# A change to a kernel

A Trainium2 kernel in raw Bass. Each change is traced through the code before it is run; then its result is given, and at the end why.

## The inputs

From the reference program:

~~~python
D_MODEL = 1024
BATCH = 1
SEQ = 512
DEPTH = 1
MEM_LEN = 256
EPS = 1e-6
SSD_HEADS = 16
SSD_HEAD_DIM = 64
SSD_WIDTH = SSD_HEADS * SSD_HEAD_DIM
SSD_GROUPS = 4
SSD_STATE = 128
CONV_WIDTH = 4
SSD_CHUNK = 128
CONV_CH = SSD_WIDTH + 2 * SSD_GROUPS * SSD_STATE
DA_HEADS = 8
DA_HEAD_DIM = 64
DA_V_DIM = 2 * DA_HEAD_DIM
DA_WIDTH = DA_HEADS * DA_V_DIM
Q_BLOCK = 128
NUM_BUCKETS = 32
MAX_DISTANCE = 128
IN_SIZES = (SSD_WIDTH, CONV_CH, SSD_HEADS, DA_WIDTH, DA_WIDTH, DA_WIDTH)
IN_WIDTH = SSD_WIDTH + CONV_CH + SSD_HEADS + 3 * DA_WIDTH
MIX_WIDTH = SSD_WIDTH + DA_WIDTH
CROSS_HEADS = 4
CROSS_HEAD_DIM = D_MODEL // CROSS_HEADS
D_FF = 2816
N_ATTN_HEADS = 8
HEAD_DIM = 64
ATTN_WIDTH = N_ATTN_HEADS * HEAD_DIM
CONV_GROUPS = 8
CONV_WIDTH_2 = 512
CONV_K = 3
D_FF_2 = 4 * D_MODEL
PLE_DIM = 256
SPLIT_SIZES = (ATTN_WIDTH, ATTN_WIDTH, ATTN_WIDTH, CONV_WIDTH_2, CONV_WIDTH_2, CONV_WIDTH_2, D_MODEL, D_MODEL)
D_IN = sum(SPLIT_SIZES)
_drawn_inputs = setup_inputs
def setup_inputs(seed=0):
    out = dict(first_inputs(seed))
    for name, value in second_inputs(seed + 1).items():
        if name != "x":
            out[name + "_2"] = value
    return out
def setup_inputs(seed=0):
    import zlib
    import numpy as np
    out = dict(_drawn_inputs(seed))
    spreads = {}
    factors = {'norm_ffn1_w': 3.701,
     'conv_b': 5.553,
     'd_skip': 5.176,
     'ssd_norm_w': 3.892,
     'subln_w': 4.89,
     'norm_cross_w': 8.0,
     'norm_mem_w': 8.0,
     'norm_ffn2_w': 6.735,
     'g_ple_2': 23.659}
    for name, (base, spread) in spreads.items():
        noise = np.random.default_rng([zlib.crc32(name.encode()), seed]).standard_normal(out[name].shape)
        drawn = base * np.exp(spread * noise) if base else spread * noise
        out[name] = __import__('jax').numpy.asarray(drawn.astype(out[name].dtype))
    for name, factor in factors.items():
        out[name] = (out[name] * factor).astype(out[name].dtype)
    return out
~~~

## The kernel

This version passes the check below. Parts that the changes do not touch are left out, as marked.

~~~python
from contextlib import ExitStack
import numpy as np
import concourse.bass as bass
from concourse import mybir
F32 = mybir.dt.float32
F32R = mybir.dt.float32r
ALU = mybir.AluOpType
ACT = mybir.ActivationFunctionType
AX_X = mybir.AxisListType.X
ds = bass.ds
P = 128
S = 512
TT = S // P
D = 1024
DC = D // P
FF = 2816
FC = FF // P
ML = 256
MT = ML // P
UC = 8
UNIT = UC * P
LINE = 2048
RING = 4
# ... lines 24 to 26 left out
SH, SHD, SG, SN = 16, 64, 4, 128
GH = SH // SG
AH, AV = 8, 128
XH = 4
KH = 8
FF2 = 4096
HC = FF2 // P // 2
LAMBDA_INIT = 0.2
# ... lines 35 to 48 stand in the diff
_u = _t = 0
for _name, _n in STAGES:
    UNIT0[_name], TILE0[_name] = _u, _t
    _u += _n
    _t += TILES.get(_name, 0)
UNITS = _u
assert UNITS % RING == 0 and all(v % 2 == 0 for v in TILE0.values())
OPERANDS = ["load", "ffn1_out", "mix_attn", "co", "ffn2_out", "branch2", "post", "pmlp"]
# ... lines 57 to 67 left out
ROWS = {"dt_bias": 0, "a_log": 16, "d_skip": 32, "lambda_q1": 48, "lambda_k1": 112, "lambda_q2": 176,
        "lambda_k2": 240}
NROWS = 304
def build(nc, wstream, xT, memT, pT, cols_d, rows_d, wdt_d, relb_d, consts_d, onehot_d, pen_d, out):
    ctx = ExitStack()
    with ctx:
        sems = {}
        def sem(name):
            if name not in sems:
                sems[name] = ctx.enter_context(nc.semaphore(name))
            return sems[name]
# ... lines 79 to 103 left out
        gx_hi = fixed("gx_hi", [DC, S], F32R)
        gx_lo = fixed("gx_lo", [DC, S], F32R)
        w_raw = fixed("w_raw", [RING, UNIT])
        w_hi = fixed("w_hi", [RING, UNIT], F32R)
        w_lo = fixed("w_lo", [RING, UNIT], F32R)
# ... lines 109 to 115 left out
        m_root = fixed("m_root", [MT])
        m_rstd = fixed("m_rstd", [MT])
# ... lines 118 to 125 left out
        eps_col = fixed("eps_col", [1])
# ... lines 127 to 130 left out
        def at(name, kb, shape, dt=F32):
            off = REGION + int(kb * 1024)
            size = int(np.prod(shape)) * 4
            assert off + size <= REGION_END, (name, off + size - REGION_END)
            return nc.alloc_sbuf_tensor_at(name, [P] + shape, dt, offset=off)
        ident, tri_le, ones, flip, neg_ge, neg_ones, tri_lt = (consts[:, i * P:(i + 1) * P] for i in range(7))
# ... lines 137 to 143 left out
        def col(name, i):
            return cols[:, COLS[name] + i:COLS[name] + i + 1]
# ... lines 146 to 185 left out
        ys_hi = at("ys_hi", 16, [DC, S], F32R)
        ys_lo = at("ys_lo", 32, [DC, S], F32R)
# ... lines 188 to 191 left out
        def in_gx(name, kb, shape):
            assert kb * 1024 + int(np.prod(shape)) * 4 <= 2 * DC * S * 4
            return nc.alloc_sbuf_tensor_at(name, [P] + shape, F32, offset=GX_HI + int(kb * 1024))
# ... lines 195 to 203 left out
        lam = in_gx("lam", 31.75, [8])
        o_nrm = in_gx("o_nrm", 0, [2, S])
# ... lines 206 to 208 left out
        o_lo = at("o_lo", 64, [AH, S], F32R)
        relb = at("relb", 80, [AH])
# ... lines 211 to 229 stand in the diff
        cv_hi = at("cv_hi", 24, [4, S], F32R)
        cv_lo = at("cv_lo", 32, [4, S], F32R)
# ... lines 232 to 260 left out
        bank = [ctx.enter_context(nc.psum_tensor(f"bank{i}", [P, S], F32)) for i in range(8)]
        bias_r = nc.dram_tensor("bias_rows", (AH, BIAS_W + 1), F32, kind="Internal").ap()
        bias_t = nc.dram_tensor("bias_spread", (AH, P, BIAS_W + 1), F32, kind="Internal").ap()
        unit_raw = [sem(f"unit_raw{i}") for i in range(RING)]
        unit_hi = sem("unit_hi")
        unit_lo = sem("unit_lo")
        unit_done = sem("unit_done")
        tile_free = sem("tile_free")
# ... lines 269 to 271 left out
        def blocks(eng, n, body, peel=0):
            for i in range(peel):
                body(i)
            if n - peel == 1:
                body(n - 1)
            elif n > peel:
                with eng.Fori(peel, n) as i:
                    body(i)
        SIDE = 28
# ... lines 281 to 286 stand in the diff
            for s in range(RING):
                sp.dma_start(w_raw[:, s, :], wstream[s]).then_inc(unit_raw[s], 16)
            with sp.Fori(1, UNITS // RING) as r:
                for s in range(RING):
                    sp.wait_ge(unit_lo, r * RING + (s - RING + 1))
                    sp.dma_start(w_raw[:, s, :], wstream[ds(r * RING + s, 1)].rearrange("a p n -> (a p) n"))\
# ... lines 293 to 298 left out
        def _(pool):
            def split_unit(r, s):
                pool.wait_ge(unit_hi, r * RING + (s + 1))
                nc.gpsimd.tensor_tensor(w_lo[:, s, :], w_raw[:, s, :], w_hi[:, s, :].bitcast(F32),
                                        ALU.subtract).then_inc(unit_lo, 1)
# ... lines 304 to 324 left out
        def _(pe):
            def products(slot, blk, dst, rhs, first, last):
                hi = w_hi[:, slot, blk * P:(blk + 1) * P]
                lo = w_lo[:, slot, blk * P:(blk + 1) * P]
                nc.tensor.matmul(dst, hi, rhs[0], start=first, stop=False)
                nc.tensor.matmul(dst, hi, rhs[1], start=False, stop=False)
                return nc.tensor.matmul(dst, lo, rhs[0], start=False, stop=last)
            def tiles(stage, rhs, chunks, body, peel=0, ready=None, n=S, hooks=(), banks=2, together=1):
# ... lines 333 to 335 left out
                def block_of(i):
# ... lines 337 to 351 left out
                    for j in range(start, body):
                        T = TILE0[stage] + i * body + j
                        wait(pe, tile_free, T - banks + 1)
                        dst = bank[j % banks][:, 0:n]
                        for uu in range(per):
                            jj = j * per + uu
                            pe.wait_ge(unit_lo, UNIT0[stage] + i * (body * per) + (jj + 1))
                            kk = range(uu * UC, min(chunks, (uu + 1) * UC))
# ... lines 360 to 368 left out
            def token_group(stage, g, lhs, n_tiles, group, order_of=(2, 3, 4, 5), between=None):
                for u in range(4):
                    U = UNIT0[stage] + 4 * g + u
                    pe.wait_ge(unit_lo, U + 1)
                    for t in range(n_tiles):
                        if u == 0 and group:
                            pe.wait_ge(sem("token_free"), group - n_tiles + t + 1)
                        for b in range(2):
                            k = 2 * u + b
                            rh = w_hi[:, U % RING, b * S:(b + 1) * S]
                            rl = w_lo[:, U % RING, b * S:(b + 1) * S]
                            dst = bank[order_of[t]][:, :]
                            a = [m[:, k, t * P:(t + 1) * P] for m in lhs]
                            nc.tensor.matmul(dst, a[0], rh, start=(k == 0), stop=False, skip_group_check=True)
                            nc.tensor.matmul(dst, a[1], rh, start=False, stop=False, skip_group_check=True)
                            mm = nc.tensor.matmul(dst, a[0], rl, start=False, stop=(k == DC - 1),
                                                  skip_group_check=True)
                    mm.then_inc(unit_done, 1)
                    if between:
                        between(4 * g + u)
# ... lines 389 to 402 left out
                    pe.wait_ge(norm_sem("col"), norm_count("col", name, 1))
# ... lines 404 to 406 left out
                    mm.then_inc(norm_sem("row"), 1)
                    if stats == 2:
                        pe.wait_ge(norm_sem("ready"), norm_count("ready", name, 1))
# ... lines 410 to 413 left out
                        mm.then_inc(norm_sem("row"), 1)
# ... lines 415 to 430 left out
            tiles("xbc", gx, DC, 4, peel=1, ready=gx_ready("ffn1_out"), hooks=norm_hooks("n_mix", "ffn1_out"))
# ... lines 432 to 486 left out
            def q_half(n):
                c, half = n // 2, n % 2
                if half == 0:
                    pe.wait_ge(unit_lo, UNIT0["q"] + c + 1)
                    pe.wait_ge(tile_free, TILE0["q"] + c)
                for k in range(4 * half, 4 * half + 4):
                    mm = products((UNIT0["q"] + c) % RING, k, bank[0][:, :], gx(k), k == 0, k == DC - 1)
                if half == 1:
                    mm.then_inc(unit_done, 1)
# ... lines 496 to 498 left out
            pe.wait_ge(sem("token_free"), 8)
# ... lines 500 to 505 left out
            def turn_y(j):
                if j == 0:
                    pe.wait_ge(sem("y_norm"), TT * SG)
                wait(pe, sem("ys_lo"), j - 1)
                for t in range(TT):
                    mm = nc.tensor.transpose(bank[6 + j % 2][:, t * P:(t + 1) * P],
                                             z_tok[:, t, j * P:(j + 1) * P], ident)
                mm.then_inc(sem("ys_turned"), 1)
            pe.wait_ge(tile_free, TILE0["k"])
            tiles("k", gx, DC, 4)
            for g in range(2):
# ... lines 517 to 531 stand in the diff
                hp = slice(c * 64, c * 64 + 64)
                nc.tensor.matmul(bank[2 + n % 3][:, 0:(i + 1) * P], q_T[hp, h, i * P:(i + 1) * P],
                                 k_T[hp, h, 0:(i + 1) * P], start=True, stop=True).then_inc(sem("score"), 1)
# ... lines 535 to 546 left out
            def values(h):
# ... lines 548 to 551 left out
                for j in range(TT):
                    w = S - j * P
                    mm = nc.tensor.matmul(bank[0][:, j * P:S], v_tok[:, j, h * AV:(h + 1) * AV],
                                          w_T[:, off:off + w], start=(j == 0), stop=(j == TT - 1),
                                          skip_group_check=True)
                    off += w
                mm.then_inc(sem("o_mm"), 1)
            def head_stat(h):
                pe.wait_ge(sem("o_squared"), h + 1)
                for t in range(TT):
                    mm = nc.tensor.matmul(bank[7][:, 384 + h * TT + t:385 + h * TT + t], o_sq[:, t * P:(t + 1) * P],
                                          ones[:, 0:1], start=True, stop=True)
                mm.then_inc(sem("o_stat"), 1)
            for h in range(AH + 2):
# ... lines 566 to 587 stand in the diff
                for t in range(TT):
                    mm = nc.tensor.matmul(bank[4 + h % 4][:, t * P:(t + 1) * P],
                                          o_rstd[:, h * TT + t:h * TT + t + 1].to_broadcast([P, P]), ident,
# ... lines 591 to 594 left out
                if k + 4 < AH:
                    factor_row(k + 4)
            for h in range(4):
# ... lines 598 to 623 stand in the diff
                for e in range(2):
                    mm = nc.tensor.matmul(bank[2 + n % 3][:, 0:ML], qx_T[:, 2 * hd + e, i * P:(i + 1) * P],
                                          kx_T[:, 2 * hd + e, :], start=(e == 0), stop=(e == 1))
# ... lines 627 to 650 left out
                    x_values((n - 4) // TT)
            tiles("co", lambda k: (ox_hi[:, k, :], ox_lo[:, k, :]), DC, 4, peel=1,
# ... lines 653 to 659 stand in the diff
                pe.wait_ge(tile_free, TILE0["conv2"] + n)
                for k in range(DC):
                    mm = products((UNIT0["conv2"] + n) % RING, k, bank[1][:, :], gx(k), k == 0, k == DC - 1)
                mm.then_inc(unit_done, 1)
# ... lines 664 to 677 left out
            def stick_c(h):
                pe.wait_ge(sem("sp_masked"), h + 1)
                for j in (0, 1, 3, 2):
                    bk, o = place[j]
                    dst = bank[2 + 3 * (h % 2) + bk]
# ... lines 683 to 688 left out
            def stick_values(h):
# ... lines 690 to 693 left out
                for j in range(TT):
                    mm = nc.tensor.matmul(bank[0][rows_, j * P:S], v2_tok[:, j, h * 64:(h + 1) * 64],
                                          st(w_buf, h % 2, j), start=(j == 0), stop=(j == TT - 1),
                                          skip_group_check=True)
# ... lines 698 to 704 stand in the diff
                for n in side_tiles(h, 0):
                    side(n)
# ... lines 707 to 714 left out
            pe.wait_ge(tile_free, TILE0["branch2"])
            pe.wait_ge(sem("o2_lo"), 4)
            pe.wait_ge(sem("cv_lo"), 4)
            with pe.Fori(0, 2) as i:
                for j in range(4):
                    pe.wait_ge(unit_lo, UNIT0["branch2"] + i * 4 + (j + 1))
                    pe.wait_ge(tile_free, i * 8 + (TILE0["branch2"] + 2 * j - 2))
# ... lines 722 to 725 left out
                    mm.then_inc(unit_done, 1)
# ... lines 727 to 731 left out
            tiles("up_a", gx, DC, 4, peel=1, ready=gx_ready("post"),
                  hooks=norm_hooks("n_mlp", "post", together=3), banks=4, together=3)
            up = lambda k: (up_hi[:, k, :], up_lo[:, k, :])
            def up_ready(half):
                def f(k):
                    if k % UC == 0:
                        pe.wait_ge(sem("up_lo"), half * HC + k + UC)
                return f
            tiles("down_a", up, HC, 4, peel=1, ready=up_ready(0))
            pe.wait_ge(tile_free, TILE0["up_b"])
# ... lines 742 to 744 left out
            pe.wait_ge(tile_free, TILE0["proj2"])
# ... lines 746 to 760 left out
            tiles("ple2", gx, DC, 4, peel=1, ready=gx_ready("pmlp"),
                  hooks=norm_hooks("n_ple", "pmlp", together=3), banks=4, together=3)
        @block.scalar
        def _(act):
            chain = [0]
            def link(ins):
                chain[0] += 1
                ins.then_inc(sem("act_chain"), 1)
                act.wait_ge(sem("act_chain"), chain[0])
# ... lines 770 to 779 left out
            def ahead(stage, i, per_block, j):
                u = UNIT0[stage] + j + RING - 1
                if isinstance(i, int):
                    round_unit(u + i * per_block, u % RING)
                else:
                    round_unit((i * per_block + u, i * (per_block // RING * 16) + 16 * (u // RING + 1)), u % RING)
            def norm(name, stats=1, width=D):
                act.wait_ge(norm_sem("stat"), norm_count("stat", name, 1))
                if stats == 1:
                    ins = nc.scalar.activation(root_col[:, 0:TT], bank[7][:, 0:TT], ACT.Sqrt, bias=eps_col[:, :],
                                               scale=1.0 / width)
# ... lines 791 to 799 left out
            def residual_stage(stage, weight, per, body=4, peel=0, beside=None):
                def block_of(i):
                    for j in range(body):
                        for uu in range(per):
                            ahead(stage, i, body * per, j * per + uu)
                        m = i * body + j
                        next_operand(stage, weight, i, j, m, TILE0[stage] + m + 1, x, tile_free)
                        if beside:
                            beside(m)
                blocks(act, 8 // body, block_of, peel)
            def just_round(stage, per_block=4):
                def block_of(i):
                    for j in range(per_block):
                        ahead(stage, i, per_block, j)
                blocks(act, dict(STAGES)[stage] // per_block, block_of)
            def token_evac(stage, g, dst, scale, n_tiles, func, factor, between=None):
                act.wait_ge(*factor)
                for u in range(4):
                    ahead(stage, 0, 4, 4 * g + u)
                    if between:
                        between(4 * g + u)
                act.wait_ge(unit_done, UNIT0[stage] + 4 * g + 4)
                for t in range(n_tiles):
                    nc.scalar.activation(dst[:, t, g * S:(g + 1) * S], bank[2 + t][:, :], func,
                                         scale=scale[:, t:t + 1]).then_inc(sem("token_free"), 1)
# ... lines 825 to 848 left out
                        act.wait_ge(tile_free, TILE0["ffn2_out"] + m + 1)
# ... lines 850 to 887 left out
            def xbc(x_part):
                def block_of(i):
                    for j in range(4):
# ... lines 891 to 895 left out
                        dst = tile_of(xs_T, c) if x_part else tile_of(bc, c - 8)
# ... lines 897 to 902 left out
            z_factor = (norm_sem("col"), norm_count("col", "n_mix", 1))
# ... lines 904 to 914 left out
            for n in range(TT * SG + 2):
                if n < TT * SG:
# ... lines 917 to 921 left out
                    for r in range(GH):
                        h = g * GH + r
                        ins = nc.scalar.activation(seg[:, b, r, :], bank[2 + b][:, r * P:(r + 1) * P], ACT.Relu,
                                                   bias=cum[:, t, h:h + 1], scale=-1.0)
# ... lines 926 to 945 left out
            v_factor = (norm_sem("col"), norm_count("col", "n_mix", 1))
            def round_y(j):
                act.wait_ge(sem("ys_turned"), j + 1)
                nc.scalar.activation(ys_hi[:, j, :], bank[6 + j % 2][:, :], ACT.Copy,
                                     scale=col("ssd_norm_w", j)).then_inc(sem("ys_hi"), 1)
# ... lines 951 to 954 left out
            def exps(h, n0, n1):
                for n in range(n0, n1):
                    i, c = n // 2, n % 2
                    act.wait_ge(sem("score_read"), h * 8 + n + 1)
                    seg = prob[:, h % 2, c, P * (i * (i + 1) // 2):P * ((i + 1) * (i + 2) // 2)]
# ... lines 960 to 1004 stand in the diff
                    norm("n_cross")
            for n in range(XH * TT + 4):
                if n < XH * TT:
                    act.wait_ge(sem("x_min"), n + 1)
                    wait(act, sem("x_turned"), n - 3)
                    nc.scalar.activation(px[:, n % 4, :], bank[2 + n % 3][:, 0:ML], ACT.Exp,
                                         bias=xmin[:, n:n + 1], scale=-1.0, accum_out=xsum[:, n:n + 1])\
# ... lines 1012 to 1024 left out
            nc.scalar.activation(fin[:, 20:24], fin[:, 8:12], ACT.Sqrt).then_inc(norm_sem("root"), 1)
            for j in range(1, 8):
                ahead("qk2", 0, 4, j)
            token_evac("v2", 0, v2_tok, rstd_col, TT, ACT.Copy, (norm_sem("col"), norm_count("col", "n_fin", 1)))
# ... lines 1029 to 1036 left out
            for h in range(KH + 2):
                for n in side_tiles(h, 0):
                    side(n)
                if h < KH:
# ... lines 1041 to 1043 left out
                    for bk, z in enumerate(by_bank(sp_buf[h % 2])):
                        act.wait_ge(sem("z_exped"), 3 * h + bk + 1)
                        nc.scalar.activation(z, z, ACT.Ln, bias=1.0).then_inc(sem("sp_lned"), 1)
# ... lines 1047 to 1062 left out
            for c in range(8):
                for g in (c, c + 8):
                    act.wait_ge(tile_free, TILE0["gates2"] + g + 1)
                    nc.scalar.activation(gates[:, g, :], gates[:, g, :], ACT.Sigmoid,
                                         bias=col("b_gate_2", g)).then_inc(sem("gate_sig"), 1)
# ... lines 1068 to 1135 left out
        def _(dve):
            chain = [0]
            def link(ins):
                chain[0] += 1
                ins.then_inc(sem("dve_chain"), 1)
                dve.wait_ge(sem("dve_chain"), chain[0])
# ... lines 1142 to 1146 left out
                nc.vector.reciprocal(rstd_col[:, :], root_col[:, 0:TT]).then_inc(norm_sem("col"), 1)
            def norm_row(name):
                dve.wait_ge(norm_sem("row"), norm_count("row", name, 1))
                nc.vector.tensor_copy(rstd_row[:, :], bank[7][:, :]).then_inc(norm_sem("ready"), 1)
                dve.wait_ge(norm_sem("ready"), norm_count("ready", name, 1))
# ... lines 1152 to 1167 left out
            def residual_stage(stage, weight, per, alpha, norm_name, body=4, peel=0, beside=None, banks=2):
                start_sums()
                def block_of(i):
                    for j in range(body):
                        m = i * body + j
                        dve.wait_ge(unit_done, UNIT0[stage] + m * per + per)
                        nc.vector.scalar_tensor_tensor(out=tile_of(x, m), in0=bank[j % banks][:, :], scalar=alpha,
                                                       in1=tile_of(x, m), op0=ALU.mult, op1=ALU.add)\
                          .then_inc(tile_free, 1)
                        add_square(stage, m)
                        split_lo(stage, weight, m, x)
                        if beside:
                            beside(m)
                blocks(dve, 8 // body, block_of, peel)
            def scaled_tiles(stage, dst, count, scale=None, body=4, row=None, first=0):
                def block_of(i):
                    for j in range(body):
                        c = i * body + j
                        dve.wait_ge(unit_done, UNIT0[stage] + first + c + 1)
                        src = bank[j % 2][:, 0:(row or rstd_row).shape[1]]
                        r = (row or rstd_row)[:, :]
                        if scale is None:
                            ins = nc.vector.tensor_tensor(tile_of(dst, c), src, r, ALU.mult)
                        else:
                            ins = nc.vector.scalar_tensor_tensor(out=tile_of(dst, c), in0=src, scalar=scale, in1=r,
                                                                 op0=ALU.mult, op1=ALU.mult)
                        ins.then_inc(tile_free, 1)
                blocks(dve, count // body, block_of)
# ... lines 1196 to 1270 left out
                    dve.wait_ge(tile_free, TILE0["xbc"] + c + 1)
# ... lines 1272 to 1285 left out
            for t in range(TT):
                ins = nc.vector.scalar_tensor_tensor(out=dt_pre[:, t, :], in0=bank[6][:, t * SH:(t + 1) * SH],
# ... lines 1288 to 1378 left out
            for j in range(DC):
                dve.wait_ge(sem("ys_hi"), j + 1)
                nc.vector.scalar_tensor_tensor(out=ys_lo[:, j, :], in0=bank[6 + j % 2][:, :],
                                               scalar=col("ssd_norm_w", j), in1=ys_hi[:, j, :].bitcast(F32),
                                               op0=ALU.mult, op1=ALU.subtract).then_inc(sem("ys_lo"), 1)
            dve.wait_ge(unit_done, UNIT0["mix_ssd"])
# ... lines 1385 to 1393 left out
            def combine(h):
# ... lines 1395 to 1403 left out
                for i in range(TT):
                    a, e = P * (i * (i + 1) // 2), P * ((i + 1) * (i + 2) // 2)
                    p0, p1 = prob[:, b, 0, a:e], prob[:, b, 1, a:e]
                    ins = nc.vector.scalar_tensor_tensor(out=p0, in0=p1, scalar=rrec[:, b, 4 + i:5 + i], in1=p0,
                                                         op0=ALU.mult, op1=ALU.add)
                ins.then_inc(sem("diffed"), 1)
            def biased(h, n):
                i, c = n // 2, n % 2
                w = (i + 1) * P
                dve.wait_ge(sem("score"), 8 * h + n + 1)
                nc.vector.tensor_tensor_reduce(
# ... lines 1415 to 1420 stand in the diff
                    if h >= 2:
                        dve.wait_ge(sem("turned"), h - 1)
                    for n in range(3):
# ... lines 1424 to 1443 stand in the diff
                if h < AH:
                    dve.wait_ge(sem("o_row"), h + 1)
# ... lines 1446 to 1448 left out
                      .then_inc(sem("o_nrmd"), 1)
                if h > 0:
# ... lines 1451 to 1472 stand in the diff
                if n > 2 and (n - 3) % TT == TT - 1 and n - 3 < XH * TT:
                    hd = (n - 3) // TT
                    dve.wait_ge(sem("x_turned"), n - 2)
                    wait(dve, sem("ox_mm"), 2 * hd)
                    for kk in range(MT):
                        nc.vector.tensor_copy(pxT[:, kk, :], bank[5 + kk][:, :]).then_inc(sem("x_pT"), 1)
# ... lines 1479 to 1500 left out
            nc.vector.tensor_tensor(rstd_col[:, :], fin[:, 24:28], fin[:, 28:32], ALU.mult)\
              .then_inc(norm_sem("col"), 1)
            dve.wait_ge(norm_sem("row"), norm_count("row", "n_fin", 1))
            nc.vector.tensor_copy(rstd_row[:, :], bank[7][:, :]).then_inc(norm_sem("ready"), 1)
            dve.wait_ge(norm_sem("row"), norm_count("row", "n_fin", 2))
            link(nc.vector.tensor_copy(rfin_row[:, :], bank[7][:, :]))
            for c in range(4):
                dve.wait_ge(unit_done, UNIT0["qk2"] + c + 1)
# ... lines 1509 to 1511 left out
            for c in range(4):
                dve.wait_ge(unit_done, UNIT0["qk2"] + 4 + c + 1)
# ... lines 1514 to 1516 left out
            def side(n):
                dve.wait_ge(unit_done, UNIT0["conv2"] + n + 1)
                dst = gates[:, n - 12, :] if n >= 12 else (cu_t if n % 3 == 1 else cc_t)[:, :]
# ... lines 1520 to 1529 left out
                    dve.wait_ge(tile_free, TILE0["conv2"] + n + 1)
# ... lines 1531 to 1537 left out
                    dve.wait_ge(tile_free, TILE0["conv2"] + n + 1)
# ... lines 1539 to 1542 left out
            for h in range(KH + 2):
# ... lines 1544 to 1552 left out
                if h < KH:
# ... lines 1554 to 1558 left out
                    for j in range(TT):
                        v = sp_buf[b][:, diag[j]:diag[j] + P]
                        ins = nc.vector.tensor_tensor(v, v, tri_lt, ALU.mult)
                    ins.then_inc(sem("sp_masked"), 1)
                    nc.vector.tensor_tensor(x[:, h, :], x[:, h, :], rfin_row[:, :], ALU.mult).then_inc(sem("x1"), 1)
                if 0 < h <= KH:
                    k = h - 1
                    dve.wait_ge(sem("w_exp"), k + 1)
                    for j in range(TT):
                        w = w_buf[k % 2][:, diag[j]:diag[j] + P]
                        ins = nc.vector.scalar_tensor_tensor(out=w, in0=w, scalar=-NEG, in1=tri_lt, op0=ALU.min,
# ... lines 1570 to 1676 left out
def _units(w):
    K, N = w.shape
    per = -(-K // UNIT)
    if K < per * UNIT:
        w = np.concatenate([w, np.zeros((per * UNIT - K, N), w.dtype)])
    return w.reshape(per, UC, P, N // P, P).transpose(3, 0, 2, 1, 4).reshape(-1, P, UNIT)
def _token_units(w):
    K, N = w.shape
    return w.reshape(K // (2 * P), 2, P, N // S, S).transpose(3, 0, 2, 1, 4).reshape(-1, P, UNIT)
# ... lines 1686 to 1698 left out
def kernel(**inputs):
# ... lines 1700 to 1703 left out
    z0, xb0 = 0, D
    dt0 = xb0 + 2048
    q0 = dt0 + 16
    gate, up = _units(v["ffn1_w_in"][0][:, :FF]), _units(v["ffn1_w_in"][0][:, FF:])
    gate2, up2 = _units(v["ffn2_w_in"][0][:, :FF]), _units(v["ffn2_w_in"][0][:, FF:])
    wo = v["w_out_mix"][0]
    branch = np.concatenate([v["w_attn_out_2"][0], v["w_conv_out_2"][0]])
# ... lines 1711 to 1723 stand in the diff
        _units(w2[:, 6 * S:]),
        _units(branch), _units(v["w_o_2"][0]),
        upw[:HC], _units(down[:FF2 // 2]), upw[HC:], _units(down[FF2 // 2:]),
        proj, _units(v["w_ple_gate_2"][0]),
# ... lines 1728 to 1753 left out
~~~

## The check

Each version is built for the chip and then run in the instruction-level simulator with its race detector on. The run must end, and the outputs must be finite and agree with the reference within bounds. A version can fail by a data race, a semaphore race, a deadlock, NaN or inf, wrong values, a read of memory that it has not written, or a refusal by the build. The simulator fills memory that was never written with NaN and refuses most reads of bytes that still belong to an earlier tile. The race detector takes semaphore waits and drains, with what follows from them, as order. Queue order serves between TensorE's matmuls and transposes, except in the row-tile case below; on another engine it does not order a compute instruction's write after an earlier compute instruction's read, whatever the distance. It also counts as data races, when nothing orders them, two engines on one PSUM bank and 32-partition quadrant, reads included; two matmuls from different row tiles of one tiling mode into one bank and quadrant; and two Pool instructions in which different Q7 cores both read or both write the same 16 partitions, the cores being counted from each operand's start partition. A wait on an engine's compute instruction covers its earlier compute instructions. Most reads of SBUF or PSUM bytes last written under another tensor's name are refused, padding included.

## Change 1, to the kernel above

~~~diff
--- before.py
+++ after.py
@@ -35,14 +35,14 @@
 BIAS_W = S + P - 1
 STAGES = [
     ("ffn1_in", 2 * FC), ("ffn1_out", 24),
-    ("xbc", 16), ("z", 8), ("q", 8), ("k", 8), ("v", 8), ("mix_ssd", 8), ("mix_attn", 8),
-    ("ck", 8), ("cv", 8), ("cq", 8), ("co", 8),
+    ("xbc", 16), ("z", 8), ("q", 8), ("k", 8), ("v", 8), ("mix_ssd", 8),
+    ("ck", 8), ("cv", 4), ("mix_attn", 8), ("cv_rest", 4), ("cq", 8), ("co", 8),
     ("ffn2_in", 2 * FC), ("ffn2_out", 24),
     ("qk2", 8), ("v2", 4), ("conv2", 12), ("gates2", 16), ("branch2", 8), ("o2", 8),
     ("up_a", HC), ("down_a", 16), ("up_b", HC), ("down_b", 16), ("proj2", 4), ("ple2", 8),
 ]
 TILES = {"ffn1_in": 2 * FC, "ffn1_out": 8, "xbc": 16, "q": 8, "k": 8, "mix_ssd": 8, "mix_attn": 8,
-         "ck": 8, "cq": 8, "co": 8, "ffn2_in": 2 * FC, "ffn2_out": 8, "qk2": 8, "conv2": 12,
+         "ck": 4, "cq": 8, "co": 8, "ffn2_in": 2 * FC, "ffn2_out": 8, "qk2": 8, "conv2": 12,
          "gates2": 16, "branch2": 16, "o2": 8, "up_a": HC, "down_a": 8, "up_b": HC, "down_b": 8,
          "proj2": 8, "ple2": 8}
 UNIT0, TILE0 = {}, {}
@@ -211,19 +211,19 @@
         onehot = at("onehot", 81, [BIAS_W + 1])
         pen = at("pen", 84, [BIAS_W + 1])
         brow = at("brow", 87, [BIAS_W + 1])
-        m_T = at("m_T", 16, [DC, ML])
-        m_hi = at("m_hi", 24, [DC, ML], F32R)
-        m_lo = at("m_lo", 32, [DC, ML], F32R)
-        kx_T = at("kx_T", 0, [DC, ML])
-        vx = at("vx", 8, [MT, D])
-        px = at("px", 40, [4, ML])
-        pxT = at("pxT", 44, [MT, S])
+        m_T = at("m_T", 8, [DC, ML])
+        m_hi = at("m_hi", 16, [DC, ML], F32R)
+        m_lo = at("m_lo", 24, [DC, ML], F32R)
+        kx_T = at("kx_T", 32, [DC, ML])
+        vx = at("vx", 40, [MT, D])
+        px = at("px", 16, [4, ML])
+        pxT = at("pxT", 20, [MT, S])
         qx_T = at("qx_T", 48, [DC, S])
         ox_hi = at("ox_hi", 64, [DC, S], F32R)
         ox_lo = at("ox_lo", 80, [DC, S], F32R)
-        m_sum = at("m_sum", 40, [ML])
-        m_row = at("m_row", 41, [ML])
-        m_sq = at("m_sq", 42, [ML])
+        m_sum = in_gx("m_sum", 0, [ML])
+        m_row = in_gx("m_row", 1, [ML])
+        m_sq = in_gx("m_sq", 2, [ML])
         q2_T = at("q2_T", 0, [4, S])
         k2_T = at("k2_T", 8, [4, S])
         v2_tok = at("v2_tok", 16, [TT, S])
@@ -281,6 +281,10 @@
         def side_tiles(h, slot):
             n = 2 + 3 * h + slot
             return (n,) if n < SIDE else ()
+        FILL = {(0, 0): ("ssd", 0), (0, 1): ("ssd", 1), (1, 0): ("ssd", 2), (1, 1): ("ssd", 3), (2, 0): ("ssd", 4),
+                (2, 1): ("ssd", 5), (3, 0): ("ssd", 6), (4, 0): ("ssd", 7), (5, 0): ("ck", 0), (5, 1): ("ck", 1),
+                (6, 0): ("ck", 2), (6, 1): ("ck", 3), (7, 0): ("cv", 0), (7, 1): ("cv", 1), (8, 0): ("cv", 2),
+                (8, 1): ("cv", 3)}
         block = ctx.enter_context(nc.Block())
         @block.sync
         def _(sp):
@@ -517,15 +521,67 @@
                 token_group("v", g, (gx_hi, gx_lo), TT, 8 + 4 * g, between=turn_y)
             pe.wait_ge(sem("token_free"), 16)
             pe.wait_ge(tile_free, TILE0["mix_ssd"])
-            def ssd_half(h, half):
-                if half == 0:
-                    pe.wait_ge(unit_lo, UNIT0["mix_ssd"] + h + 1)
-                    pe.wait_ge(tile_free, TILE0["mix_ssd"] + h)
-                for k in range(4 * half, 4 * half + 4):
-                    mm = products((UNIT0["mix_ssd"] + h) % RING, k, bank[1][:, :], (ys_hi[:, k, :], ys_lo[:, k, :]),
+            def ssd_unit(n):
+                pe.wait_ge(unit_lo, UNIT0["mix_ssd"] + n + 1)
+                pe.wait_ge(tile_free, TILE0["mix_ssd"] + n)
+                for k in range(DC):
+                    if n == 0:
+                        pe.wait_ge(sem("ys_lo"), k + 1)
+                    mm = products((UNIT0["mix_ssd"] + n) % RING, k, bank[1][:, :], (ys_hi[:, k, :], ys_lo[:, k, :]),
                                   k == 0, k == DC - 1)
-                if half == 1:
+                mm.then_inc(unit_done, 1)
+            def ck_pair(n):
+                pe.wait_ge(tile_free, TILE0["ck"] + n)
+                if n == 0:
+                    pe.wait_ge(sem("m_rowed"), 2)
+                for e in range(2):
+                    u = 2 * n + e
+                    pe.wait_ge(unit_lo, UNIT0["ck"] + u + 1)
+                    for k in range(DC):
+                        if u == 0:
+                            pe.wait_ge(sem("m_lo"), k + 1)
+                        mm = products((UNIT0["ck"] + u) % RING, k, bank[1][:, e * ML:(e + 1) * ML],
+                                      (m_hi[:, k, :], m_lo[:, k, :]), k == 0, k == DC - 1)
                     mm.then_inc(unit_done, 1)
+            def cv_unit(stage, u, dst):
+                U = UNIT0[stage] + u
+                pe.wait_ge(unit_lo, U + 1)
+                for kk in range(DC // 2):
+                    k = u % 2 * (DC // 2) + kk
+                    rh = w_hi[:, U % RING, kk * 256:(kk + 1) * 256]
+                    rl = w_lo[:, U % RING, kk * 256:(kk + 1) * 256]
+                    for t in range(MT):
+                        a = [m[:, k, t * P:(t + 1) * P] for m in (m_hi, m_lo)]
+                        o = dst[:, t * 256:(t + 1) * 256]
+                        nc.tensor.matmul(o, a[0], rh, start=(k == 0 and t == 0), stop=False, skip_group_check=True)
+                        nc.tensor.matmul(o, a[1], rh, start=False, stop=False, skip_group_check=True)
+                        mm = nc.tensor.matmul(o, a[0], rl, start=False, stop=(k == DC - 1), skip_group_check=True)
+                mm.then_inc(unit_done, 1)
+            def fill(h, slot):
+                kind, n = FILL.get((h, slot), (None, 0))
+                if kind == "ssd":
+                    ssd_unit(n)
+                elif kind == "ck":
+                    ck_pair(n)
+                elif kind == "cv":
+                    if n == 0:
+                        pe.wait_ge(tile_free, TILE0["mix_attn"])
+                    elif n % 2 == 0:
+                        pe.wait_ge(sem("cv_read"), n)
+                    cv_unit("cv", n, bank[1])
+            def m_stat():
+                pe.wait_ge(sem("m_sum"), DC + 1)
+                for t in range(MT):
+                    mm = nc.tensor.matmul(bank[7][:, 416 + t:417 + t], m_sum[:, t * P:(t + 1) * P], ones[:, 0:1],
+                                          start=True, stop=True)
+                mm.then_inc(sem("m_stat"), 1)
+            def m_rows():
+                pe.wait_ge(sem("m_col"), 1)
+                pe.wait_ge(tile_free, TILE0["ck"])
+                for t in range(MT):
+                    mm = nc.tensor.matmul(bank[1][:, t * P:(t + 1) * P], m_rstd[:, t:t + 1].to_broadcast([P, P]),
+                                          ident, start=True, stop=True)
+                mm.then_inc(sem("m_rowed"), 1)
             def score(h, i, c):
                 n = h * 8 + i * 2 + c
                 wait(pe, sem("score_read"), n - 2)
@@ -566,22 +622,22 @@
                 if h < AH:
                     for n in range(3):
                         score(h, n // 2, n % 2)
-                if h < AH - 1:
-                    ssd_half(h, 0)
-                elif h == AH:
-                    ssd_half(AH - 1, 0)
-                    ssd_half(AH - 1, 1)
+                if h == 4:
+                    m_stat()
+                fill(h, 0)
                 if 0 < h <= AH:
                     turn(h - 1)
                 if h < AH:
                     for n in range(3, 8):
                         score(h, n // 2, n % 2)
-                    if h < AH - 1:
-                        ssd_half(h, 1)
+                if h == 4:
+                    m_rows()
+                fill(h, 1)
                 if 0 < h <= AH:
                     values(h - 1)
                 if h > 1:
                     head_stat(h - 2)
+            pe.wait_ge(sem("cv_read"), 4)
             pe.wait_ge(sem("o_col"), 1)
             def factor_row(h):
                 wait(pe, sem("o_nrmd"), h - 3)
@@ -598,26 +654,11 @@
                 factor_row(h)
             tiles("mix_attn", lambda k: (o_hi[:, k, :], o_lo[:, k, :]), DC, 4, peel=1, banks=4, together=3,
                   ready=head_ready)
-            def m_stat():
-                pe.wait_ge(sem("m_sum"), DC + 1)
-                for t in range(MT):
-                    mm = nc.tensor.matmul(bank[6][:, t:t + 1], m_sum[:, t * P:(t + 1) * P], ones[:, 0:1],
-                                          start=True, stop=True)
-                mm.then_inc(sem("m_stat"), 1)
-            def m_rows():
-                pe.wait_ge(sem("m_col"), 1)
-                for t in range(MT):
-                    mm = nc.tensor.matmul(bank[6][:, t * P:(t + 1) * P], m_rstd[:, t:t + 1].to_broadcast([P, P]),
-                                          ident, start=True, stop=True)
-                mm.then_inc(sem("m_rowed"), 1)
-            tiles("ck", lambda k: (m_hi[:, k, :], m_lo[:, k, :]), DC, 4, peel=1, n=ML,
-                  ready=lambda k: pe.wait_ge(sem("m_lo"), k + 1),
-                  hooks=(((0, 7), m_stat), ((1, 7), m_rows)))
-            for g in range(2):
-                token_group("cv", g, (m_hi, m_lo), MT, 16 + 2 * g)
+            for n in range(4):
+                cv_unit("cv_rest", n, bank[4 + n // 2])
             tiles("cq", gx, DC, 4, peel=1, ready=gx_ready("mix_attn"), hooks=norm_hooks("n_cross", "mix_attn"))
             pe.wait_ge(tile_free, TILE0["co"])
-            pe.wait_ge(sem("token_free"), 20)
+            pe.wait_ge(sem("cv_read"), 8)
             def x_score(n):
                 hd, i = n // TT, n % TT
                 wait(pe, sem("x_exp"), n - 2)
@@ -653,7 +694,7 @@
                   ready=lambda k: pe.wait_ge(sem("ox_lo"), k + 1))
             ffn("ffn2", "n_ffn2", "co")
             tiles("qk2", gx, DC, 4, peel=1, ready=gx_ready("ffn2_out"), hooks=norm_hooks("n_fin", "ffn2_out", 2))
-            token_group("v2", 0, (gx_hi, gx_lo), TT, 20)
+            token_group("v2", 0, (gx_hi, gx_lo), TT, 16)
             pe.wait_ge(tile_free, TILE0["conv2"])
             def side(n):
                 pe.wait_ge(unit_lo, UNIT0["conv2"] + n + 1)
@@ -698,7 +739,7 @@
                 mm.then_inc(sem("o2_mm"), 1)
             side(0)
             side(1)
-            pe.wait_ge(sem("token_free"), 24)
+            pe.wait_ge(sem("token_free"), 20)
             for h in range(KH + 2):
                 if h < KH:
                     stick_z(h)
@@ -960,45 +1001,65 @@
                     nc.scalar.activation(seg, seg, ACT.Exp, bias=amin[:, h % 2, c * 4 + i:c * 4 + i + 1], scale=-1.0,
                                          accum_out=rsum[:, h % 2, c * 4 + i:c * 4 + i + 1])\
                       .then_inc(sem("exped"), 1)
+            def cv_evac(stage, g, n, src):
+                act.wait_ge(unit_done, UNIT0[stage] + 2 * n + 2)
+                for t in range(MT):
+                    nc.scalar.activation(vx[:, t, (g + n) * 256:(g + n + 1) * 256], src[:, t * 256:(t + 1) * 256],
+                                         ACT.Copy, scale=m_rstd[:, t:t + 1]).then_inc(sem("cv_read"), 1)
+            def fill(h, slot):
+                kind, n = FILL.get((h, slot), (None, 0))
+                if kind == "ssd":
+                    ahead("mix_ssd", 0, 4, n)
+                elif kind == "ck":
+                    ahead("ck", 0, 4, 2 * n)
+                    ahead("ck", 0, 4, 2 * n + 1)
+                elif kind == "cv":
+                    ahead("cv", 0, 4, n)
+                if h < 4:
+                    act.wait_ge(sem("m_sum"), 2 * h + slot + 1)
+                    nc.scalar.activation(m_sq[:, :], m_T[:, 2 * h + slot, :], ACT.Square).then_inc(sem("m_square"), 1)
+            act.dma_start(m_T[:, :, :], memT.rearrange("(m p) s -> p m s", p=P)).then_inc(sem("m_in"), 16)
+            act.wait_ge(sem("m_in"), 16)
             for h in range(AH + 1):
                 if h < AH:
                     exps(h, 0, 3)
+                fill(h, 0)
+                if h == 4:
+                    act.wait_ge(sem("m_stat"), 1)
+                    nc.scalar.activation(m_root[:, :], bank[7][:, 416:416 + MT], ACT.Sqrt, bias=eps_col[:, :],
+                                         scale=1.0 / D).then_inc(sem("m_root"), 1)
                 if h > 0:
                     act.wait_ge(sem("turned"), h)
                     wait(act, sem("o_mm"), h - 1)
                     nc.scalar.copy(w_T[:, 0:S], bank[5][:, :]).then_inc(sem("wT_act"), 1)
                 if h < AH:
-                    ahead("mix_ssd", 0, 4, h)
                     exps(h, 3, 8)
                 if h + 2 < AH:
                     load_bias(h + 2)
+                fill(h, 1)
+                if h == 4:
+                    act.wait_ge(unit_done, UNIT0["ck"])
+                    for m in range(DC):
+                        nc.scalar.activation(m_hi[:, m, :], m_T[:, m, :], ACT.Copy, scale=col("norm_mem_w", m))\
+                          .then_inc(sem("m_hi"), 1)
+                if h == AH - 1:
+                    cv_evac("cv", 0, 0, bank[1])
                 if h > 0:
                     act.wait_ge(sem("o_copied"), h)
                     wait(act, sem("o_stat"), h - 1)
                     nc.scalar.activation(o_sq[:, :], o_un[:, h - 1, :], ACT.Square).then_inc(sem("o_squared"), 1)
-            act.wait_ge(unit_done, UNIT0["mix_attn"])
-            act.dma_start(m_T[:, :, :], memT.rearrange("(m p) s -> p m s", p=P)).then_inc(sem("m_in"), 16)
+            cv_evac("cv", 0, 1, bank[1])
             act.wait_ge(sem("o_stat"), AH)
             nc.scalar.activation(o_root[:, :], bank[7][:, 384:384 + TT * AH], ACT.Sqrt, bias=eps_col[:, :], scale=1.0 / AV)\
               .then_inc(sem("o_rooted"), 1)
             for h in range(AH):
                 act.wait_ge(sem("o_nrmd"), h + 1)
                 nc.scalar.copy(o_hi[:, h, :], o_nrm[:, h % 2, :]).then_inc(sem("o_hi"), 1)
-            def memory_tile(m):
-                if m == 0:
-                    act.wait_ge(sem("m_in"), 16)
-                act.wait_ge(sem("m_sum"), m + 1)
-                nc.scalar.activation(m_sq[:, :], m_T[:, m, :], ACT.Square).then_inc(sem("m_square"), 1)
-                nc.scalar.activation(m_hi[:, m, :], m_T[:, m, :], ACT.Copy, scale=col("norm_mem_w", m))\
-                  .then_inc(sem("m_hi"), 1)
-            residual_stage("mix_attn", "norm_cross_w", 1, body=8, peel=1, beside=memory_tile)
-            act.wait_ge(sem("m_stat"), 1)
-            nc.scalar.activation(m_root[:, :], bank[6][:, 0:MT], ACT.Sqrt, bias=eps_col[:, :], scale=1.0 / D)\
-              .then_inc(sem("m_root"), 1)
-            just_round("ck")
-            act.wait_ge(sem("m_col"), 1)
-            for g in range(2):
-                token_evac("cv", g, vx, m_rstd, MT, ACT.Copy, (sem("m_col"), 1))
+            residual_stage("mix_attn", "norm_cross_w", 1, body=8, peel=1)
+            for n in range(2):
+                ahead("cv_rest", 0, 4, 2 * n)
+                ahead("cv_rest", 0, 4, 2 * n + 1)
+                cv_evac("cv_rest", 2, n, bank[4 + n])
             for j in range(8):
                 ahead("cq", 0, 4, j)
                 if j == 0:
@@ -1415,6 +1476,23 @@
                     prob[:, h % 2, c, P * (i * (i + 1) // 2):P * ((i + 1) * (i + 2) // 2)],
                     bank[2 + (8 * h + n) % 3][:, 0:w], bias_h[h % 2][:, S - w:S], 1.0, -NEG, ALU.add, ALU.min,
                     amin[:, h % 2, c * 4 + i:c * 4 + i + 1]).then_inc(sem("score_read"), 1)
+            def fill(h, slot):
+                kind, n = FILL.get((h, slot), (None, 0))
+                if kind == "ssd":
+                    dve.wait_ge(unit_done, UNIT0["mix_ssd"] + n + 1)
+                    nc.vector.tensor_tensor(x[:, n, :], bank[1][:, :], x[:, n, :], ALU.add).then_inc(tile_free, 1)
+                elif kind == "ck":
+                    dve.wait_ge(unit_done, UNIT0["ck"] + 2 * n + 2)
+                    nc.vector.tensor_tensor(kx_T[:, 2 * n:2 * n + 2, :],
+                                            bank[1][:, :].rearrange("p (a b) -> p a b", a=2),
+                                            m_row[:, :].unsqueeze(1).to_broadcast([P, 2, ML]), ALU.mult)\
+                      .then_inc(tile_free, 1)
+                if h < 4:
+                    m = 2 * h + slot
+                    dve.wait_ge(sem("m_square"), m + 1)
+                    dve.wait_ge(sem("m_sum"), m + 1)
+                    nc.vector.tensor_tensor(m_sum[:, :], m_sum[:, :], m_sq[:, :], ALU.add).then_inc(sem("m_sum"), 1)
+            nc.vector.memset(m_sum[:, :], 0.0).then_inc(sem("m_sum"), 1)
             for h in range(AH + 1):
                 if h < AH:
                     dve.wait_ge(sem(f"bias_in{h % 2}"), 16 * (h // 2 + 1))
@@ -1424,20 +1502,31 @@
                         biased(h, n)
                 if h > 0:
                     combine(h - 1)
+                fill(h, 0)
                 if h < AH:
                     for n in range(3, 8):
                         biased(h, n)
+                if h == 4:
+                    dve.wait_ge(sem("m_root"), 1)
+                    nc.vector.reciprocal(m_rstd[:, :], m_root[:, :]).then_inc(sem("m_col"), 1)
                 if h > 0:
                     dve.wait_ge(sem("turned"), h)
                     wait(dve, sem("o_mm"), h - 1)
                     nc.vector.tensor_copy(w_T[:, S:S + 384], bank[6][:, 0:384]).then_inc(sem("wT_dve"), 1)
                     nc.vector.tensor_copy(w_T[:, S + 384:NB], bank[7][:, 0:384]).then_inc(sem("wT_dve"), 1)
+                if h == 4:
+                    dve.wait_ge(sem("m_rowed"), 1)
+                    nc.vector.tensor_copy(m_row[:, :], bank[1][:, 0:ML]).then_inc(sem("m_rowed"), 1)
+                    dve.wait_ge(sem("m_rowed"), 2)
+                    for m in range(DC):
+                        dve.wait_ge(sem("m_hi"), m + 1)
+                        nc.vector.scalar_tensor_tensor(out=m_lo[:, m, :], in0=m_T[:, m, :],
+                                                       scalar=col("norm_mem_w", m), in1=m_hi[:, m, :].bitcast(F32),
+                                                       op0=ALU.mult, op1=ALU.subtract).then_inc(sem("m_lo"), 1)
+                fill(h, 1)
+                if h > 0:
                     dve.wait_ge(sem("o_mm"), h)
                     nc.vector.tensor_copy(o_un[:, h - 1, :], bank[0][:, :]).then_inc(sem("o_copied"), 1)
-                if h != AH - 1:
-                    m = min(h, AH - 1)
-                    dve.wait_ge(unit_done, UNIT0["mix_ssd"] + m + 1)
-                    nc.vector.tensor_tensor(x[:, m, :], bank[1][:, :], x[:, m, :], ALU.add).then_inc(tile_free, 1)
             dve.wait_ge(sem("o_rooted"), 1)
             nc.vector.reciprocal(o_rstd[:, :], o_root[:, :]).then_inc(sem("o_col"), 1)
             for h in range(AH + 1):
@@ -1451,22 +1540,7 @@
                     dve.wait_ge(sem("o_hi"), h)
                     nc.vector.tensor_tensor(o_lo[:, h - 1, :], o_nrm[:, (h - 1) % 2, :],
                                             o_hi[:, h - 1, :].bitcast(F32), ALU.subtract).then_inc(sem("o_lo"), 1)
-            nc.vector.memset(m_sum[:, :], 0.0).then_inc(sem("m_sum"), 1)
-            def memory_tile(m):
-                dve.wait_ge(sem("m_square"), m + 1)
-                dve.wait_ge(sem("m_sum"), m + 1)
-                nc.vector.tensor_tensor(m_sum[:, :], m_sum[:, :], m_sq[:, :], ALU.add).then_inc(sem("m_sum"), 1)
-                dve.wait_ge(sem("m_hi"), m + 1)
-                nc.vector.scalar_tensor_tensor(out=m_lo[:, m, :], in0=m_T[:, m, :], scalar=col("norm_mem_w", m),
-                                               in1=m_hi[:, m, :].bitcast(F32), op0=ALU.mult, op1=ALU.subtract)\
-                  .then_inc(sem("m_lo"), 1)
-            residual_stage("mix_attn", "norm_cross_w", 1, 1.0, "n_cross", body=8, peel=1, beside=memory_tile,
-                           banks=4)
-            dve.wait_ge(sem("m_root"), 1)
-            nc.vector.reciprocal(m_rstd[:, :], m_root[:, :]).then_inc(sem("m_col"), 1)
-            dve.wait_ge(sem("m_rowed"), 1)
-            link(nc.vector.tensor_copy(m_row[:, :], bank[6][:, 0:ML]))
-            scaled_tiles("ck", kx_T, 8, row=m_row)
+            residual_stage("mix_attn", "norm_cross_w", 1, 1.0, "n_cross", body=8, peel=1, banks=4)
             norm("n_cross")
             scaled_tiles("cq", qx_T, 8, scale=-0.0625)
             for n in range(XH * TT + 5):
@@ -1711,13 +1785,14 @@
     down = v["w_down_2"][0]
     proj = v["w_ple_proj_2"][0].reshape(2, P, 4, 2, P).transpose(2, 1, 3, 0, 4).reshape(4, P, UNIT // 2)
     proj = np.concatenate([proj, np.zeros_like(proj)], axis=2)
+    values = v["w_cv"][0].reshape(2, DC // 2, P, 4, 256).transpose(3, 0, 2, 1, 4).reshape(-1, P, UNIT)
     upw = _units(v["w_up_2"][0])
     stream = np.concatenate([
         _interleave(gate, up), _units(v["ffn1_w_out"][0]),
         _units(w_mix[:, xb0:dt0]), _token_units(w_mix[:, z0:xb0]),
         _units(w_mix[:, q0:q0 + D]), _units(w_mix[:, q0 + D:q0 + 2 * D]), _token_units(w_mix[:, q0 + 2 * D:]),
-        _units(wo[:D]), _units(wo[D:]),
-        _units(v["w_ck"][0]), _token_units(v["w_cv"][0]), _units(v["w_cq"][0]), _units(v["w_co"][0]),
+        _units(wo[:D]),
+        _units(v["w_ck"][0]), values[:4], _units(wo[D:]), values[4:], _units(v["w_cq"][0]), _units(v["w_co"][0]),
         _interleave(gate2, up2), _units(v["ffn2_w_out"][0]),
         _units(w2[:, :2 * S]), _token_units(w2[:, 2 * S:3 * S]),
         _interleave(_units(w2[:, 4 * S:5 * S]), _units(w2[:, 5 * S:6 * S]), _units(w2[:, 3 * S:4 * S])),
~~~

### Trace

1. Hunks in order.
- STAGES/TILES: `ck` (now 4 tiles) and 4 units of `cv` go before `mix_attn`, with `cv_rest` (4 units) after it.
- Layout: m_T to 8, m_hi 16, m_lo 24, kx_T 32, vx 40, px 16, pxT 20; m_sum, m_row, m_sq into the gx area at 0, 1, 2 KiB.
- FILL table: keyed by (head, slot).
- PE: `ssd_unit`, `ck_pair`, `cv_unit`, `fill`; `m_stat` now in bank 7 columns 416:418, `m_rows` in bank 1, both at h == 4; `cv_rest` into banks 4 and 5; `token_free` counts lowered by 4.
- ACT: `cv_evac`, `fill`, the memT load before the loop, `m_root` read from bank 7, `m_hi` at h == 4.
- DVE: `fill`, m_sum, m_rstd, m_row, m_lo inside the loop.
- Host: stream order and the `values` repack.

2. Stream counts. `cv` 4 plus `cv_rest` 4 equals the old 8, so UNITS is unchanged. The tile count falls by 4 and every later TILE0 stays even. The stream emits wo[:D], w_ck, values[:4], wo[D:], values[4:], w_cq, which is the STAGES order. `values` becomes (4 column groups, 2 halves, P, 4, 256): unit u covers group u//2 and k half u%2, as `k = u % 2 * (DC // 2) + kk` expects. `token_free` loses the 4 increments of old `cv`, so 20 to 16 and 24 to 20 agree.

3. Memory. m_hi (16..24) and m_lo (24..32) replace ys_hi; kx_T and vx (32..48) replace ys_lo. ACT writes m_hi after `act.wait_ge(unit_done, UNIT0["ck"])`, so every `mix_ssd` matmul has read ys. m_lo follows `m_hi`; kx_T and vx follow ck and cv units. px and pxT land on m_hi after `cv_rest` has finished. m_T at 8 and m_sum at gx 0 depend on tensors whose declarations are left out (lines 188 to 208); what else lives there during attention cannot be formed. For gx itself, the printed `dve.wait_ge(unit_done, UNIT0["mix_ssd"])` stands ahead of the memset, so the q, k and v matmuls are done. o_nrm overlays m_row only after the attention loop.

4. m_sum chain. The memset makes m_sum 1. At m=0 ACT waits 1, squares, and m_square is 1; DVE waits m_square 1 and m_sum 1, adds, and m_sum is 2. At m=4 (h=2, slot 0) the waits are 5 and 5. At m=7 (h=3, slot 1) they are 8 and 8, and m_sum ends at 9. PE `m_stat` waits DC + 1 = 9. m_sq is rewritten only after the previous add. This chain is sound.

5. Filler units. `ssd_unit(n)` waits tile_free TILE0+n, so bank 1 is free of the DVE read of tile n-1; DVE adds after unit n is done. Unit 0 runs at (0,0), unit 5 at (2,1), unit 7 at (4,0). `ahead` rounds three units onward in stage order, so unit 7 was requested at ssd 4. `m_rows` waits `tile_free, TILE0["ck"]`, meaning all eight adds are done. `ck_pair(0)` waits m_rowed 2, which DVE raises after its copy of bank 1. The cv units alternate through `cv_read`: cv 2 waits 2, which ACT raises at h=7 after `cv_evac("cv", 0, 0, bank[1])`. No circular wait appears.

6. Bank 7 at h == 4 on the writing side. `m_stat` writes bank 7 columns 416:418. head_stat uses 384 + h*4 + t, at most 415, so the columns do not meet. DVE's read `bank[7][:, 0:384]` of the previous head precedes `wT_dve`. `values(2)` consumes that w_T in iteration 3, before `m_stat` on PE; its exact waits are left out, but it needs that data. The write therefore appears safe.

7. Bank 7 at h == 4 on the reading side. ACT runs exps(4, 0, 3), `fill(4, 0)`, `act.wait_ge(sem("m_stat"), 1)`, then `nc.scalar.activation(m_root[:, :], bank[7][:, 416:416 + MT], ACT.Sqrt, ...).then_inc(sem("m_root"), 1)`. PE runs `m_stat()`, `fill(4, 0)`, then `turn(3)`. Does turn write bank 7? DVE fetches its result by `tensor_copy(w_T[:, S + 384:NB], bank[7][:, 0:384])` after `turned`, so it does, on all 128 partitions. What holds turn(3) until the Sqrt has read?

8. Candidate orders for step 7.
- `fill(4, 0)` on PE is `ssd_unit(7)`: it waits unit_lo for a unit rounded at ssd 4, and tile_free raised by DVE for ssd 6 at (3,0). Neither follows m_root.
- turn(3) consumes `combine(3)`, marked by `diffed`; combine needs the exps of head 3, which ACT issues in iteration 3, ahead of the Sqrt.
- The first use of `m_root` is DVE's `dve.wait_ge(sem("m_root"), 1)`, after `fill(4, 0)` and `biased` 3 to 7. It gives `m_col`, for which PE waits only in `m_rows()`, after turn(3).
- ACT's next increments after the Sqrt are `wT_act`, which waits `turned` 4, the result of turn(3) itself.
The waits inside turn are left out, but they are unchanged lines, and the former m_root read stood after mix_attn; they can hardly name this read.

9. Consequence. The Sqrt on ACT and the transposes of turn(3) on PE touch bank 7, all quadrants, with nothing between them. Disjoint columns do not help: the Trainium skill's PSUM page says that a different address in the same bank and quadrant still collides, and that guarding goes by bank and quadrant. The former `m_stat` used bank 6 when no turn was pending.

10. Remaining places. `cv_rest` banks 4 and 5 were last read for o_nrm, and mix_attn's operands follow those reads. `cv_unit` starts only at k == 0 and t == 0, so its second half finds cleared bits and overwrites, as the skill's PSUM page states. The ck broadcast operand [P, 2, ML] matches in shape, with one PSUM input. The final cv evacuation is covered by `pe.wait_ge(sem("cv_read"), 8)`.

11. Weighing. The unordered pair on bank 7 in iteration 4 is present on every schedule, because no chain of waits leads from the Sqrt to turn(3). The unseen overlays at m_T and m_sum are only possible. The forecast is a data race reported as a PSUM bank conflict between ACT's m_root read and PE's turn(3).

Verdict before the run: it fails with a data race (chance of passing: 14 in 100).

### Result

The version failed with a data race.

~~~text
PsumBankConflict: PSUM bank conflict (core 0): PE WRITE(bank7) and the earlier Activation READ(bank7) both use PSUM bank 7, partitions 0-31, and nothing orders them: the earlier instruction is Activation instruction #418 and engine PE is only synchronized with Activation instructions through #412.
Prior Instruction I-9179 : ACT Activation wait:S[m_stat]>=1 out=[dt.float32@m_root_65_set:[[2, 128], [1, 2]]] in=[dt.float32@bank7_set+416:[[512, 128], [1, 2]], dt.float32@eps_col_72_set:[[1, 128], [1, 1]], 0.0009765625, 0] func=ActivationFunctionType.Sqrt  update:S[m_root]++1
Current Instruction I-2945 :  PE Matmult out=[dt.float32@bank7_set:[[512, 128], [1, 128]]] in=[dt.float32@consts_58_set:[[896, 128], [1, 128]], dt.float32@prob_118_set+3200:[[5120, 128], [1, 128]]] start_tensor_calc=True stop_tensor_calc=True is_transpose=True tile_size=(128, 128) tile_position=(0, 0) 
~~~

## Trying a fix

Steps 7 to 9 found this. Activation #418 is the `m_root` Sqrt reading `bank7_set+416`; PE, synchronized only through Activation #412, issues I-2945 of `turn(3)` in bank 7. PE needs a wait on `m_root` before the turn, placed after `fill(4, 0)`, which uses only bank 1.

~~~diff
--- before.py
+++ after.py
@@ -626,4 +626,6 @@
                     m_stat()
                 fill(h, 0)
+                if h == 4:
+                    pe.wait_ge(sem("m_root"), 1)
                 if 0 < h <= AH:
                     turn(h - 1)
~~~

The Sqrt now completes before any transpose of `turn(3)`. It needs only the first three scores, `fill(4, 0)` and `m_stat`, all issued by PE earlier, so no circular wait should arise. DVE's later bank 7 copy follows `turned`, hence the Sqrt too. What remains is a fault hidden behind the first one: the cv evacuation, the moved tensors against left-out declarations, or banks 4 and 5 in `cv_rest`. Their printed waits appear complete. Chance of passing: 80 in 100.

The patched version passed the check.

The pass confirms that one wait orders the Sqrt before `turn(3)` and that nothing else printed fails in the simulator; the patched version was not run on a chip. The patch cures the fault and gives up the overlap of `turn(3)` with ACT's first three exps of head 4. The forecast's "needs only" omits DVE: those exps wait for `score_read`, which DVE raises in `biased`. Its `fill(4, 0)` holds only for ACT's own rounding there: no printed wait puts the Sqrt behind PE's `ssd_unit(7)`.

## Why change 1 failed

The rule that decides the case is in the check's text and on the Trainium skill's PSUM page: two engines that nothing orders on one bank and quadrant can collide even at disjoint columns. Before the change the read used bank 6 after `mix_attn`, and `m_rows` rewrote that bank only after `m_col`. By that page an overlap raises `PSUM_COLLISION` and can spoil the colliding reads, so the results could be wrong on a chip too.

The trace in hindsight. Steps 7 to 9 decided it, and the message confirms them. The recounts of `m_sum` (9), of the head_stat columns (at most 415) and of the units hold. Steps 3, 6 and 8 rested on left-out lines: the overlays at m_T and m_sum, the waits of `values`, and those inside `turn`. The message settles the last. The patched version leaves the m_T and m_sum placement unchanged and passes, so the overlay doubt of step 3 shows no fault in the simulator.

To carry over. When a small statistic is moved into a PSUM bank that another loop step also writes, look for a wait, or a chain of waits, that orders its write and its read against each other engine's accesses to that bank and quadrant; spare columns give no protection.
